# A change to a kernel

A Trainium2 kernel in raw Bass. Each change is traced through the code before it is run; then its result is given, and at the end why.

## The inputs

From the reference program:

~~~python
D_MODEL = 2048
BATCH = 1
SEQ = 256
DEPTH = 1
DEC_BATCH = 8
DEC_SEQ = 1
PAST_LEN = 2048
PAGE_SIZE = 128
D_MIX = D_MODEL
D_HGRN = D_MIX // 2
HGRN_DK = 128
HGRN_DV = 128
HGRN_HEADS = D_HGRN // HGRN_DV
D_FORGET = HGRN_HEADS * HGRN_DK
D_POOL = D_MIX - D_HGRN
POOL_WINDOWS = (2, 4, 8, 16)
N_POOL = len(POOL_WINDOWS)
D_PG = D_POOL // N_POOL
POOL_BUF = max(POOL_WINDOWS) - 1
D_IN = 2 * D_FORGET + 2 * D_HGRN + D_POOL
D_FF = -(-(8 * D_MODEL) // (3 * 256)) * 256
PLE_DIM = 256
CHUNK = 16
EPS = 1e-6
kernel_name = "hymba_hgrn2_multiscale_pool_decoder"
_drawn_inputs = setup_inputs
def setup_inputs(seed: int = 0) -> dict:
    key = jax.random.key(seed)
    ks = jax.random.split(key, 20)
    f32 = jnp.float32
    def nrm(k, shape, scale):
        return jax.random.normal(k, shape, f32) * scale
    def gain(k, shape):
        return 1.0 + 0.02 * jax.random.normal(k, shape, f32)
    return {
        'x_prompt': nrm(ks[0], (BATCH, SEQ, D_MODEL), 1.0),
        'x_sample': nrm(ks[1], (DEC_BATCH, DEC_SEQ, D_MODEL), 1.0),
        'state_hgrn': nrm(ks[2], (DEPTH, DEC_BATCH, HGRN_HEADS, HGRN_DK, HGRN_DV), 0.5),
        'state_pool': nrm(ks[3], (DEPTH, DEC_BATCH, POOL_BUF, D_POOL), 1.0),
        'p_prompt': nrm(ks[4], (DEPTH, BATCH, SEQ, PLE_DIM), 1.0),
        'p_sample': nrm(ks[5], (DEPTH, DEC_BATCH, DEC_SEQ, PLE_DIM), 1.0),
        'g_mix': gain(ks[6], (DEPTH, D_MODEL)),
        'w_in': nrm(ks[7], (DEPTH, D_MODEL, D_IN), D_MODEL ** -0.5),
        'lb_logits': nrm(ks[8], (DEPTH, D_FORGET), 0.5),
        'g_head': gain(ks[9], (DEPTH, HGRN_DV)),
        'w_pool': nrm(ks[10], (DEPTH, N_POOL, D_PG, D_PG), D_PG ** -0.5),
        'pool_scale': gain(ks[11], (DEPTH, D_POOL)),
        'w_out': nrm(ks[12], (DEPTH, D_MIX, D_MODEL), D_MIX ** -0.5),
        'g_ffn': gain(ks[13], (DEPTH, D_MODEL)),
        'w_gate_up': nrm(ks[14], (DEPTH, D_MODEL, 2 * D_FF), D_MODEL ** -0.5),
        'w_down': nrm(ks[15], (DEPTH, D_FF, D_MODEL), D_FF ** -0.5),
        'w_ple': nrm(ks[16], (DEPTH, PLE_DIM, D_MODEL), PLE_DIM ** -0.5),
        'g_ple': gain(ks[17], (DEPTH, D_MODEL)),
        'w_ple_gate': nrm(ks[18], (DEPTH, D_MODEL, D_MODEL), D_MODEL ** -0.5),
        'g_final': gain(ks[19], (D_MODEL,)),
    }
def setup_inputs(seed=0):
    import zlib
    import numpy as np
    out = dict(_drawn_inputs(seed))
    spreads = {}
    factors = {'g_head': 7.106, 'pool_scale': 5.444, 'g_ffn': 4.746, 'g_ple': 7.438, 'g_final': 2.91}
    for name, (base, spread) in spreads.items():
        noise = np.random.default_rng([zlib.crc32(name.encode()), seed]).standard_normal(out[name].shape)
        drawn = base * np.exp(spread * noise) if base else spread * noise
        out[name] = __import__('jax').numpy.asarray(drawn.astype(out[name].dtype))
    for name, factor in factors.items():
        out[name] = (out[name] * factor).astype(out[name].dtype)
    return out
~~~

## The kernel

This version passes the check below. Parts that the changes do not touch are left out, as marked.

~~~python
from contextlib import ExitStack
import numpy as np
import concourse.bass as bass
from concourse import mybir
ALU = mybir.AluOpType
ACT = mybir.ActivationFunctionType
F32 = mybir.dt.float32
F16 = mybir.dt.float16
U8 = mybir.dt.uint8
P = 128
D = 2048
KT = D // P
SEQ = 256
NSAMP = 8
TOK = SEQ + NSAMP
HEADS = 8
# ... lines 17 to 22 left out
DFF = 5632
FT = DFF // P
EPS = 1e-6
LEVELS = 8
COLS = 512
BLOCK_KT = 2
TPG = COLS // P
RAW_SLOTS = 4
HL_SLOTS = 8
AHEAD = 4
WSCALE = 1024.0
NSCALE = 8.0
HSCALE = 0.25
# ... lines 36 to 38 left out
C_H = 1.0 / (WSCALE * HSCALE)
# ... lines 40 to 43 left out
VEC_AT = {}
# ... lines 45 to 48 left out
    def __init__(self, prev, groups, bpg, closed=False, vstep=None, after_pad=0, dmas=1,
                 narrow=False, by_block=False, tpg=TPG):
        self.dmas, self.narrow = dmas, narrow
        self.groups, self.bpg, self.closed, self.after_pad = groups, bpg, closed, after_pad
# ... lines 53 to 66 left out
    def block(self, i, j):
        return i * self.bpg + (self.b0 + j)
    def raw_slot(self, j):
        return (self.v0 + j) % RAW_SLOTS
    def hl_slot(self, j, half=0):
        return (self.v0 + half * self.vstep + j) % HL_SLOTS
# ... lines 73 to 95 left out
for _ in range(OUT_GROUPS - 1):
# ... lines 97 to 99 left out
for _ in range(OUT_GROUPS):
# ... lines 101 to 103 left out
S_FFN = Stage(S_FFN0, DFF // 256 - 1, 8, by_block=True)
S_DOWN = Stage(S_FFN, D // 256, FT // 4, vstep=FT // 4 + 1, by_block=True, tpg=2)
S_GATE = Stage(S_DOWN, 4, 8, after_pad=1, narrow=True)
NBLOCKS = S_GATE.b_end
SIG_FFN = 6 * TPG
SIG_GATE = SIG_FFN + 2 * (DFF // 256)
IN_COLS = (0, 2, 4, 1, 3, 5, 6, 7, 8, 9)
IN_KIND = ("q", "f", "v", "q", "f", "v", "g", "g", "u", "u")
IN_HALF = (0, 0, 0, 1, 1, 1, 0, 1, 0, 1)
IN_GATED = (0, 1, 3, 4, 6, 7)
IN_BLOCKS = S_IN.b_end
# ... lines 115 to 121 left out
X_TURN_AT, X_LOAD_AT, PT_AT, CONST_AT = 42, 16, 16, 8
# ... lines 123 to 141 left out
JOBS = [("xs", "dve"), ("xq", "dve"), ("vec", "dve")]
JOBS += [(f"n1_{k}", "dve") for k in range(KT)]
for _b in range(MIX_END):
    if _b == PT_AT:
        JOBS += [(f"pt_{k}", "dve") for k in range(2)]
    for _c in range(QUADS):
# ... lines 148 to 170 left out
    if _b == BUF_AT:
        JOBS += [("sb", "dve")]
    if _b in U_LAST_AT:
        JOBS += [(f"ut_{U_LAST_AT.index(_b)}", "act")]
    if _b == OSS_AT:
        JOBS += [("oss", "dve")]
    if _b in O_MIX_AT:
        JOBS += [(f"ot_{O_MIX_AT.index(_b)}", "dve")]
JOBS += [("hs", "dve"), ("hb", "dve"), ("es", "dve")]
# ... lines 180 to 188 stand in the diff
def job_value(name):
    return JOB[name] + 1
def drained_value(n):
    return sum(e == JOBS[n][1] for _, e in JOBS[:n + 1])
def drain_of(name):
    return JOBS[JOB[name]][1], drained_value(JOB[name])
def build(nc, io):
    with ExitStack() as ctx:
        def sb(name, shape, dt=F32):
            return ctx.enter_context(nc.sbuf_tensor(name, shape, dt))
        def sem(name):
            return ctx.enter_context(nc.semaphore(name))
        raw = sb("raw", [P, RAW_SLOTS, BLOCK_KT * COLS])
        hl = sb("hl", [P, 2, HL_SLOTS * BLOCK_KT * COLS], F16)
        hi, lo = (hl[:, n, :].rearrange("p (s c) -> p s c", s=HL_SLOTS) for n in range(2))
# ... lines 204 to 206 left out
        big = sb("big", [P, 6 * HEADS * TOK])
        hid = sb("hid", [P, KT * TOK])
        n_hi = nrm[:, 0:KT * TOK // 2].bitcast(F16).rearrange("p (k t) -> p k t", t=TOK)
        n_lo = nrm[:, KT * TOK // 2:].bitcast(F16).rearrange("p (k t) -> p k t", t=TOK)
# ... lines 211 to 214 left out
        e_all = xe[:, 0:KT * TOK].rearrange("p (k t) -> p k t", t=TOK)
        h_all = hid[:, :].rearrange("p (k t) -> p k t", t=TOK)
# ... lines 217 to 229 left out
        ple_tok = big[:, 3 * D:3 * D + 2 * PLE].rearrange("p (a d) -> p a d", a=2)
        ple_smp = big[0:NSAMP, 3 * D + 2 * PLE:3 * D + 3 * PLE]
        vec_rows = big[0:NVEC, 3 * D + 3 * PLE:3 * D + 3 * PLE + P]
        junk = big[:, 4 * D:5 * D]
        masks_f = big[:, 5 * D:5 * D + MASKS]
        spare = xe[:, KT * TOK:]
        comb = spare[:, 0:2 * TOK]
        comb2 = comb.rearrange("p (a t) -> p a t", a=2)
        u2 = spare[:, 2 * TOK:2 * TOK + HALF_T]
# ... lines 239 to 245 stand in the diff
        k_end_tok = mix[:, 1536:2560].rearrange("p (h a d) -> p h a d", h=4, a=2)
        v_tok = mix[:, 2560:3584].rearrange("p (h a v) -> p h a v", h=4, a=2)
        kv_smp = xe[:, 0:512].bitcast(F16).rearrange("p (s h j d) -> p s h j d", s=2, h=2, j=2)
        buf_tok = xe[0:NSAMP * POOL_BUF, 1024:2048]
        WPAD = 16
        win = [xe[:, 2048 + 544 * n:2592 + 544 * n].rearrange("p (h t) -> p h t", h=2) for n in range(2)]
# ... lines 252 to 266 left out
        gate_t = sb("gate_t", [P, TPG, TOK])
        a32 = sb("a32", [P, 2, TOK])
        tg32 = sb("tg32", [P, 2, TOK])
        ident = sb("ident", [P, P])
        ones = sb("ones", [P, P])
# ... lines 272 to 282 left out
        ss = sb("ss", [P, 3])
        rs = sb("rs", [P, 3])
        rt = sb("rt", [P, HEADS * 2])
        ss_o = sb("ss_o", [P, HEADS, 2])
        rs_o = sb("rs_o", [P, HEADS, 2])
        o_smp = sb("o_smp", [P, HEADS, NSAMP])
        o_sq = sb("o_sq", [P, HEADS, NSAMP])
        o_ms = sb("o_ms", [P, HEADS, NSAMP])
        pt_hi = sb("pt_hi", [P, 2, TOK], F16)
# ... lines 292 to 298 stand in the diff
        xs_sq = mix[:, 0:KT * NSAMP].rearrange("p (k b) -> p k b", b=NSAMP)
        xs_n = mix[:, KT * NSAMP:2 * KT * NSAMP].rearrange("p (k b) -> p k b", b=NSAMP)
        xs_ssq = mix[:, 2 * KT * NSAMP:2 * KT * NSAMP + NSAMP]
        idle16 = hi[:, HL_SLOTS - 1, 0:TOK]
        acc = ctx.enter_context(nc.psum_tensor("acc", [P, TPG, 512], F32))
        wrk = ctx.enter_context(nc.psum_tensor("wrk", [P, JOB_BANKS, 512], F32))
# ... lines 305 to 317 left out
        landed = [sem(f"landed{s}") for s in range(RAW_SLOTS)]
        hi_done, lo_done, used = sem("hi_done"), sem("lo_done"), sem("used")
        acc_done, acc_free = sem("acc_done"), sem("acc_free")
        gate_ready = sem("gate_ready")
        job_done = sem("job_done")
        drained = {"act": sem("drained_act"), "dve": sem("drained_dve")}
        x_in = [sem("x_in0"), sem("x_in1"), sem("x_in_smp")]
        id_in, c_in, v_in, p_in, buf_in = sem("id_in"), sem("c_in"), sem("v_in"), sem("p_in"), sem("buf_in")
        state_in = [sem("state_in0"), sem("state_in1")]
        state_out = [sem("state_out0"), sem("state_out1")]
        stored, buf_stored = sem("stored"), sem("buf_stored")
        const_ready, idle_ready, xq_ready, ns_ready = sem("const_ready"), sem("idle_ready"), sem("xq_ready"), sem("ns_ready")
        xs_ready, ns_hi = sem("xs_ready"), sem("ns_hi")
        x_blk_in, masks_ready, x_ready = sem("x_blk_in"), sem("masks_ready"), sem("x_ready")
        sq_ready, mean_ready, rstd_ready, xn_ready = sem("sq_ready"), sem("mean_ready"), sem("rstd_ready"), sem("xn_ready")
        n_hi_ready, n_ready, n_odd = sem("n_hi_ready"), sem("n_ready"), sem("n_odd")
        q16_ready, s_hi_ready, s_lo_ready = sem("q16_ready"), sem("s_hi_ready"), sem("s_lo_ready")
        lev_ready, tot_ready, zero_ready = sem("lev_ready"), sem("tot_ready"), sem("zero_ready")
        sf_out = sem("sf_out")
        pool_ready, pd_hi_ready, pd_ready = sem("pool_ready"), sem("pd_hi_ready"), sem("pd_ready")
        mix_tmp, mix_hi, mix_ready = sem("mix_tmp"), sem("mix_hi"), sem("mix_ready")
        chain = sem("chain")
# ... lines 340 to 346 stand in the diff
            sem(n) for n in ("t_ready", "sum_ready", "p1_ready", "up_chain", "ff_hi_ready"))
        down_sums, down_p1, h_ready, nh_ready = (sem(n) for n in ("down_sums", "down_p1", "h_ready", "nh_ready"))
        half_done = sem("half_done")
        named = {"used": used, "acc_done": acc_done}
        def ntmp(k):
            return (a32, tg32)[k % 4 // 2][:, k % 2, :]
        def y_bank(eng, name):
            eng.wait_ge(job_done, job_value(name))
            return wrk[:, JOB[name] % JOB_BANKS, :]
        def y_cols(c):
            return slice(Y_GROUPS[c][0] * P, (Y_GROUPS[c][-1] + 1) * P)
        def wait_tile(eng, st, i, n, j=0):
            name, value = st.tile_done(i, n, j)
            eng.wait_ge(named[name], value)
        def rows(ap):
            return ap.rearrange("o (k p) n -> p (o k) n", p=P)
        w_in, w_out, w_ple, w_down, w_gate = (rows(io[n]) for n in ("w_in", "w_out", "w_ple", "w_down", "w_ple_gate"))
        w_gu = io["w_gate_up"].rearrange("o (k p) (s n) -> p (o k) s n", p=P, s=2)
        w_pool = io["w_pool"].rearrange("o g (k p) n -> p (o g) k n", p=P)
        block = ctx.enter_context(nc.Block())
        @block.sync
        def _(sp):
            def load(st, i, j, src, first=False):
                if not first:
                    sp.wait_ge(lo_done, st.block(i, j) - st.raw_before(i, j) + 1)
                s = st.raw_slot(j)
                dst = raw[:, s, :]
                if st.dmas == 2:
                    dst = dst.rearrange("p (k s n) -> p k s n", k=BLOCK_KT, s=2)
                    for half in range(2):
                        sp.dma_start(dst[:, :, half, :], src[:, :, half, :]).then_inc(landed[s], 16)
# ... lines 378 to 382 left out
                sp.dma_start(dst, src).then_inc(landed[s], 16)
# ... lines 384 to 389 left out
            sp.dma_start(x_tok[:, 0, :], io["x_prompt"][0, 0:P, :]).then_inc(x_in[0], 16)
            sp.dma_start(x_tok[:, 1, :], io["x_prompt"][0, P:SEQ, :]).then_inc(x_in[1], 16)
# ... lines 392 to 410 left out
            with sp.Fori(0, S_DOWN.groups) as i:
                for j in range(S_DOWN.bpg):
                    load(S_DOWN, i, j, w_down[:, 4 * j:4 * j + 4, bass.ds(i * 256, 256)])
            for j in range(8):
                load(S_GATE, 0, j, std(w_gate)(0, j))
            with sp.Fori(1, S_GATE.groups - 1) as i:
                for j in range(8):
# ... lines 418 to 433 stand in the diff
            sp.wait_ge(state_out[1], 16 * PAIRS)
        @block.gpsimd
        def _(pool):
            def load_state(h):
                pool.dma_start(state[:, h % 2, :, :], io["state_hgrn"][0, :, h, :, :].rearrange("b d v -> d b v"))\
                    .then_inc(state_in[h % 2], 16)
            for name, n in VEC_ROWS:
                at = VEC_AT[name][0]
                src = io[name].rearrange("a (k p) -> (a k) p", p=P) if name != "g_final" else \
                    io[name].rearrange("(k p) -> k p", p=P)
                pool.dma_start(vec_rows[at:at + n, :], src).then_inc(v_in, 16)
            pool.wait_ge(x_in[1], 16)
            pool.dma_start(rcnt[:], io["c_rcnt"]).then_inc(c_in, 16)
            pool.dma_start(win_sel[:], io["c_win"]).then_inc(c_in, 16)
            pool.dma_start(ple_tok, io["p_prompt"][0, 0].rearrange("(a p) d -> p a d", p=P)).then_inc(p_in, 16)
            pool.dma_start(ple_smp, io["p_sample"][0, :, 0, :]).then_inc(p_in, 16)
            pool.wait_ge(lo_done, 8)
            load_state(0)
            load_state(1)
            pool.wait_ge(drained["dve"], drain_of(f"n1_{KT - 1}")[1])
            pool.dma_start(buf_tok, io["state_pool"][0].rearrange("b j c -> (b j) c")).then_inc(buf_in, 16)
# ... lines 455 to 462 left out
            def x_blocks(ns):
                for n in ns:
                    m, q = n // 4, n % 4
                    pool.wait_ge(lo_done, X_LOAD_AT + AHEAD + 2 * n // 3)
                    src = io["x_prompt"][0, 32 * m:32 * m + 32, :].rearrange("r (k q f) -> r k q f", q=4, f=32)
# ... lines 468 to 492 left out
        def _(act):
            def split(st, i, j, half=0):
                act.wait_ge(landed[st.raw_slot(j)], 16 * st.landed(i, j))
                b = st.block(i, j)
                if not (isinstance(b, int) and b < HL_SLOTS):
                    act.wait_ge(used, b - st.hl_before(i, j) + 1)
                nc.scalar.activation(hi[:, st.hl_slot(j, half), :], raw[:, st.raw_slot(j), :], ACT.Copy,
                                     scale=WSCALE).then_inc(hi_done, 1)
            def gates(st, i, ns, c, j=0, reuse=False):
                for n in ns:
                    if reuse:
                        act.wait_ge(acc_free, st.tile(i, n) - (TPG - 1))
                    wait_tile(act, st, i, n, j)
                    if st is S_IN and IN_KIND[i] == "f":
                        head, tail, smp = pieces(gate_t[:, n, :])
                        nc.scalar.activation(head, acc[:, n, 0:P], ACT.Sigmoid, scale=c)
                        nc.scalar.activation(backwards(tail), acc[:, n, P:SEQ], ACT.Sigmoid, scale=c)
                        nc.scalar.activation(smp, acc[:, n, SEQ:TOK], ACT.Sigmoid, scale=c).then_inc(gate_ready, 1)
                        continue
                    nc.scalar.activation(gate_t[:, n, :], acc[:, n, 0:TOK], ACT.Sigmoid, scale=c).then_inc(gate_ready, 1)
# ... lines 513 to 526 left out
            def wait_job(name):
                act.wait_ge(job_done, job_value(name))
# ... lines 529 to 733 left out
            def next_high(i):
                act.wait_ge(h_ready, i + 1)
                at = bass.ds(i * 2, 2)
                nc.scalar.activation(n_hi[:, at, :], h_all[:, at, :], ACT.Copy, scale=HSCALE).then_inc(nh_ready, 1)
            def down_group(i, half, nxt, first=False):
                split(S_DOWN, i, 4, half)
                if first:
                    ff_high(S_FFN.groups)
                    split(S_DOWN, i, 5, half)
                    act.wait_ge(mean_ready, 5)
                    nc.scalar.activation(rstd_bc, rstd_bc, ACT.Sqrt).then_inc(rstd_ready, 1)
# ... lines 745 to 754 left out
                if not first:
                    act.wait_ge(used, S_DOWN.block(i, S_DOWN.bpg - 1) + (1 if nxt is S_DOWN else 0))
                    nc.scalar.activation(comb[:, 0:HALF_T], banks[half].p1, ACT.Copy).then_inc(down_p1, 1)
# ... lines 758 to 762 left out
            down_group(S_DOWN.groups - 2, 0, S_DOWN)
            down_group(S_DOWN.groups - 1, 1, S_GATE)
            act.wait_ge(e_ready, KT)
            group(S_GATE, 0, lambda: gates(S_GATE, 0, range(TPG), C_H), between=lambda: next_high(S_DOWN.groups - 1))
            with act.Fori(1, S_GATE.groups - 1) as i:
                group(S_GATE, i, lambda: gates(S_GATE, i, range(TPG), C_H, reuse=True))
            last = S_GATE.groups - 1
# ... lines 770 to 801 stand in the diff
            stt, ts, tt = nc.vector.scalar_tensor_tensor, nc.vector.tensor_scalar, nc.vector.tensor_tensor
            def link(ins):
                if isinstance(ins, str):
                    dve.wait_ge(drained["dve"], drain_of(ins)[1])
                    return
                links[0] += 1
                ins.then_inc(chain, 1)
                dve.wait_ge(chain, links[0])
            def split(st, i, j, half=0):
                dve.wait_ge(hi_done, st.block(i, j) + 1)
                stt(lo[:, st.hl_slot(j, half), :], raw[:, st.raw_slot(j), :], WSCALE, hi[:, st.hl_slot(j, half), :],
                    ALU.mult, ALU.subtract).then_inc(lo_done, 1)
# ... lines 814 to 824 left out
            def wait_job(name):
                dve.wait_ge(job_done, job_value(name))
            def newton(r, v, tmp):
                link(stt(tmp, r, -0.5, r, ALU.mult, ALU.mult))
                link(tt(tmp, tmp, v, ALU.mult))
                return stt(r, tmp, 1.5, r, ALU.add, ALU.mult)
            def token_rstd(name, n):
                ts(ss[:, 0:2], bank(name)[:, 0:2], 1.0 / D, EPS, ALU.mult, ALU.add)
                link(drain(ts(ss[0:NSAMP, 2:3], bank(name)[0:NSAMP, 2:3], 1.0 / D, EPS, ALU.mult, ALU.add), name))
# ... lines 834 to 841 left out
            def drain(ins, name):
                ins.then_inc(drained["dve"], 1)
                return name
            def bank(name):
                return wrk[:, JOB[name] % JOB_BANKS, :]
# ... lines 847 to 872 left out
            def v(name):
                at, n = VEC_AT[name]
# ... lines 875 to 878 left out
            def x_scaled(a, c):
                cols = slice(c * COLS, (c + 1) * COLS)
# ... lines 881 to 928 left out
            def one(x, i, n=0):
                return x[:, bass.ds(i * TPG + n, 1)]
            def tile_of(x, i, n):
                return one(x, i, n).rearrange("p a t -> p (a t)")
# ... lines 933 to 1346 left out
            def next_low(i):
                dve.wait_ge(nh_ready, i + 1)
                at = bass.ds(i * 2, 2)
# ... lines 1350 to 1367 left out
            def down_group(i, half, nxt, first=False):
                def sums(u, f):
# ... lines 1370 to 1422 left out
                stt(h, comb2, C_FF, h, ALU.mult, ALU.add).then_inc(h_ready, 1)
# ... lines 1424 to 1430 left out
            def gate_tile(i, n, summed=True):
                dve.wait_ge(gate_ready, i * TPG + (SIG_GATE + n + 1))
                h = tile_of(h_all, i, n)
                stt(tg32[:, 0, :], gate_t[:, n, :], one(g_ple, i, n), tile_of(e_all, i, n),
                    ALU.mult, ALU.mult).then_inc(acc_free, 1)
                dve.wait_ge(acc_free, S_GATE.tile(i, n) + 1)
                tt(h, h, tg32[:, 0, :], ALU.add).then_inc(gate_chain, 1)
                dve.wait_ge(gate_chain, (i * TPG + n) * 3 + 1)
                tt(h_sq, h, h, ALU.mult).then_inc(gate_chain, 1)
                if summed:
                    dve.wait_ge(gate_chain, (i * TPG + n) * 3 + 2)
                    tt(h_ssq, h_ssq, h_sq, ALU.add).then_inc(gate_chain, 1)
            def evac_gate(i):
                for n in range(TPG):
                    gate_tile(i, n)
            at, n = VEC_AT["g_ple"]
            g_ple = vec[:, at:at + n]
            gf = VEC_AT["g_final"][0]
            g_fin = vec[:, gf:gf + KT]
# ... lines 1450 to 1456 stand in the diff
            with dve.Fori(1, S_GATE.groups - 1) as i:
                group(S_GATE, i, lambda: evac_gate(i), between=lambda n: gained(i - 1) if n == 5 else None)
            last_gate = S_GATE.groups - 1
# ... lines 1460 to 1498 stand in the diff
            def first_block(small):
                for kk in range(BLOCK_KT):
                    pe.wait_ge(drained["dve"], drain_of(f"n1_{kk}")[1])
                    for n in range(TPG):
                        out, cols = acc[:, n, 0:TOK], slice(kk * COLS + n * P, kk * COLS + (n + 1) * P)
                        mm(out, hi[:, 0, cols], n_hi[:, kk, :], start=kk == 0, stop=False)
                        mm(out, hi[:, 0, cols], n_lo[:, kk, :], start=False, stop=False)
                        last = mm(out, lo[:, 0, cols], n_hi[:, kk, :], start=False, stop=False)
                        if kk:
                            next(small, None)
# ... lines 1509 to 1516 stand in the diff
                    small = woven(j) if woven else iter(())
                    narrow = st.one_tile(i)
                    if st is S_IN and j == 0 and i == 0:
                        first_block(small)
                        continue
                    for n in (j // 2,) if narrow else range(TPG):
                        if j == 0 or st.closed or (narrow and j % 2 == 0):
                            t = st.tile(i, n, j)
                            if st is S_IN and IN_KIND[i - 1] == "f":
                                pe.wait_ge(gate_ready, TPG * IN_GATED.index(i - 1) + n + 1)
                            elif sigmoid_frees:
                                pe.wait_ge(gate_ready, t - (S_GATE.t0 - SIG_GATE) - (TPG - 1))
                            elif not (isinstance(t, int) and t < TPG):
                                pe.wait_ge(acc_free, t - (TPG - 1))
                        out = acc[:, n, 0:TOK]
                        for kk in range(8 if narrow else BLOCK_KT):
                            at, kt = layout(j, n, kk) if layout else (kk * COLS + n * P, BLOCK_KT * j + kk)
                            if narrow:
                                at, kt = kk * P, 8 * (j % 2) + kk
                            wh = hi[:, st.hl_slot(j), at:at + P]
                            wl = lo[:, st.hl_slot(j), at:at + P]
                            first = kk == 0 and (j == 0 or st.closed)
                            final = kk == BLOCK_KT - 1 and (j == st.bpg - 1 or st.closed)
                            if narrow:
                                first, final = kk == 0 and j % 2 == 0, kk == 7 and j % 2 == 1
                            mm(out, wh, x_hi[:, kt, :], start=first, stop=False)
                            next(small, None)
                            mm(out, wh, x_lo[:, kt, :], start=False, stop=False)
                            next(small, None)
                            last = mm(out, wl, x_hi[:, kt, :], start=False, stop=final)
                            if narrow:
                                if kk == 7:
                                    last.then_inc(used, 1)
                            elif kk == BLOCK_KT - 1:
                                if n == TPG - 1:
                                    last.then_inc(used, 1)
                                elif final:
                                    last.then_inc(acc_done, 1)
                            next(small, None)
                    for _ in small:
                        pass
            def job(name):
                n = JOB[name]
                if n >= JOB_BANKS:
                    pe.wait_ge(drained[JOBS[n - JOB_BANKS][1]], drained_value(n - JOB_BANKS))
                return wrk[:, n % JOB_BANKS, :]
# ... lines 1563 to 1619 left out
            def sample_kv(p):
                pe.wait_ge(kv4_ready, p // 2 + 1)
                out = job(f"kv_{p}").bitcast(F16)
                for n in range(8):
                    at = 16 * (p % 2) + 4 * (n % 4)
# ... lines 1625 to 1834 left out
            def corrections(b, slot, s, q, x_hi, x_lo, kt, t, begin, end, done, n):
# ... lines 1836 to 1844 left out
                for out, left, right, ready in ((b.p2, w(0, 1), r(1, 0), 0), (b.p4, w(1, 1), rs_(3), 0),
# ... lines 1846 to 1850 left out
                    for a in range(2):
                        mm(out, left(0, a), right(1, a), start=begin and a == 0 and out is b.p1, stop=False,
                           skip_group_check=True)
                        last = mm(out, left(1, a), right(0, a), start=False, stop=end and a == 1, skip_group_check=True)
                return last
            def ffn_block(i, j):
                pe.wait_ge(lo_done, S_FFN.block(i, j) + 1)
                slot, up, jj = S_FFN.hl_slot(j), j // 4, j % 4
                fast = up and j // 2 - 2 in FAST_PAIRS
                for m in range(2):
# ... lines 1861 to 1865 left out
                    for kk in range(4):
                        at, kt = kk * 256 + m * P, 4 * jj + kk
                        wh, wl = hi[:, slot, at:at + P], lo[:, slot, at:at + P]
                        mm(out, wh, n_hi[:, kt, :], start=jj == 0 and kk == 0, stop=False, skip_group_check=bool(up))
                        if not fast:
                            mm(out, wh, n_lo[:, kt, :], start=False, stop=False, skip_group_check=bool(up))
                            last = mm(out, wl, n_hi[:, kt, :], start=False, stop=jj == 3 and kk == 3,
                                      skip_group_check=bool(up))
# ... lines 1874 to 1887 left out
            def down_block(i, half, j, plain, final=False):
# ... lines 1889 to 1893 left out
                slot, b = S_DOWN.hl_slot(j, half), last_banks if final else banks[half]
                fast = not plain and any(j - a in (0, 1) for a in DOWN_PAIRS)
                end = j == S_DOWN.bpg - 1
                for m in range(2):
                    out = (b.a, b.b)[m][:, 0:TOK]
                    for kk in range(4):
                        at, kt = kk * 256 + m * P, 4 * j + kk
                        wh, wl = hi[:, slot, at:at + P], lo[:, slot, at:at + P]
# ... lines 1902 to 1926 left out
            down_group(S_DOWN.groups - 1, 1, final=True)
            def y_transposes(c):
                ks = Y_GROUPS[c]
                pe.wait_ge(hg_ready, ks[-1] + 1)
                for a in range(2):
                    out = job(f"yp_{c}_{a}")
                    for n, k in enumerate(ks):
                        last = nc.tensor.transpose(out[:, n * P:(n + 1) * P], h_all[:, k, a * P:(a + 1) * P], ident[:])
# ... lines 1935 to 1972 stand in the diff
_OUTS = [("y_prompt", (1, SEQ, D)), ("y_sample", (NSAMP, 1, D)), ("new_hgrn_prompt", (1, 1, HEADS, DK, P)),
         ("new_pool_prompt", (1, 1, POOL_BUF, 1024)), ("new_hgrn_sample", (1, NSAMP, HEADS, DK, P)),
         ("new_pool_sample", (1, NSAMP, POOL_BUF, 1024))]
def _constants():
    s, t = np.arange(P)[:, None], np.arange(P)[None, :]
    masks = [s == t]
# ... lines 1979 to 1991 left out
def kernel(**inputs):
# ... lines 1993 to 1995 left out
    arrays, io = {}, {}
    given = {n: np.ascontiguousarray(inputs[n]) for n in _INS} | _constants()
    for name, a in given.items():
        arrays[f"in_{name}_dram"] = a
        io[name] = nc.dram_tensor(f"in_{name}_dram", a.shape, mybir.dt.from_np(a.dtype), kind="ExternalInput").ap()
    for name, shape in _OUTS:
        io[name] = nc.dram_tensor(f"out_{name}_dram", shape, F32, kind="ExternalOutput").ap()
# ... lines 2003 to 2005 left out
~~~

## The check

Each version is built for the chip and then run in the instruction-level simulator with its race detector on. The run must end, and the outputs must be finite and agree with the reference within bounds. A version can fail by a data race, a semaphore race, a deadlock, NaN or inf, wrong values, a read of memory that it has not written, or a refusal by the build. The simulator fills memory that was never written with NaN and refuses most reads of bytes that still belong to an earlier tile.

## Change 1, to the kernel above

~~~diff
--- before.py
+++ after.py
@@ -180,9 +180,12 @@
 Y_GROUPS = (range(0, 4), range(4, 8), range(8, 12))
 Y_AT = (1, 3, 5)
 for _c in range(3):
-    JOBS += [(f"yp_{_c}_0", "dve"), (f"yp_{_c}_1", "act"), (f"yq_{_c}", "dve")]
-JOBS += [("ya", "dve"), ("ys", "dve"), ("yp_3_0", "dve"), ("yp_3_1", "act"), ("yq_3", "act")]
-Y_LATE, Y_CUT = 12 * P, 6 * P
+    JOBS += [(f"yp_{_c}_0", "dve"), (f"yp_{_c}_1", "act")]
+JOBS += [("ya", "dve"), ("yp_3_1", "act"), ("yq", "act"), ("yb", "dve"), ("yp_3_0", "act")]
+Y_LATE, Y_CUT, Y_EARLY = 12 * P, 6 * P, 8 * P
+LATE_TILES = (2, 3)
+LATE_COLS, LAST_COLS = slice(P, TOK), slice(0, P)
+SUMS_BEHIND, LAST_TURNS_BEHIND = 30, 8
 JOB = {name: n for n, (name, _) in enumerate(JOBS)}
 JOB_BANKS = 4
 MASKS = P + 2 * (P - 2)
@@ -239,7 +242,7 @@
         e_sq, e_ssq = (spare[:, 660 + n * TOK:660 + (n + 1) * TOK] for n in range(2))
         x_blk = big[:, 4 * HEADS * TOK:4 * HEADS * TOK + KT * SEQ].rearrange("p (k t) -> p k t", t=SEQ)
         y_tok = big[:, 0:2 * D].rearrange("p (a d) -> p a d", a=2)
-        y_smp = big[0:NSAMP, 2 * D:3 * D]
+        h_smp, y_smp = (big[:, 2 * D + n * P:2 * D + (n + 1) * P] for n in range(2))
         pd_hi = big[:, 0:HEADS * TOK // 2].bitcast(F16).rearrange("p (k t) -> p k t", t=TOK)
         pd_lo = big[:, HEADS * TOK // 2:HEADS * TOK].bitcast(F16).rearrange("p (k t) -> p k t", t=TOK)
         scores = mix[:, 0:1536].rearrange("p (a h t) -> p a h t", a=3, h=4)
@@ -292,7 +295,7 @@
         pt_lo = sb("pt_lo", [P, 2, TOK], F16)
         h_sq, h_ssq = a32[:, 0, :], a32[:, 1, :]
         k_pack = a32[:].rearrange("p a t -> p (a t)")[:, 0:4 * P].rearrange("p (h t) -> p h t", h=4)
-        rstd_bc = gate_t[:, TPG - 1, :]
+        rstd_bc, smp_sums = gate_t[:, TPG - 1, :], gate_t[:, 0, 0:P]
         diag, diag_smp = tg32[:, 0, 0:SEQ], tg32[0:NSAMP, 1, 0:NSAMP]
         ss10, rs10, nt10 = (gate_t[:, n, 0:2 + NSAMP] for n in range(3))
         sq_act, sq_dve = gate_t[:, 3, 0:2], gate_t[:, 3, 8:10]
@@ -340,7 +343,8 @@
         esum_ready, hsq_ready, diag_ready = sem("esum_ready"), sem("hsq_ready"), sem("diag_ready")
         out_chain, ffn_chain, down_chain, gate_chain = (sem(n) for n in ("out_chain", "ffn_chain", "down_chain", "gate_chain"))
         e_rstd, e_ready, osq_ready, kv4_ready, xn_bc, rs_final = sem("e_rstd"), sem("e_ready"), sem("osq_ready"), sem("kv4_ready"), sem("xn_bc"), sem("rs_final")
-        y_scaled_dve, y_scaled_act = sem("y_scaled_dve"), sem("y_scaled_act")
+        y_scaled = sem("y_scaled")
+        tail_acc, tail_sig, tail_chain, hg_part = sem("tail_acc"), sem("tail_sig"), sem("tail_chain"), sem("hg_part")
         rs0_ready, xn_act, packed = sem("rs0_ready"), sem("xn_act"), sem("packed")
         ff_ready, hg_ready, xn_o = sem("ff_ready"), sem("hg_ready"), sem("xn_o")
         t_ready, sum_ready, p1_ready, up_chain, ff_hi_ready = (
@@ -418,16 +422,17 @@
                     load(S_GATE, i, j, std(w_gate)(i, j))
             for j in range(8):
                 load(S_GATE, S_GATE.groups - 1, j, one_tile(w_gate)(S_GATE.groups - 1, j))
-            for n, cols in enumerate((slice(0, Y_CUT), slice(Y_CUT, D))):
-                sp.wait_ge(y_scaled_dve, n + 1)
-                if n == 1:
-                    sp.wait_ge(drained["dve"], drain_of("yp_3_0")[1])
+            sp.wait_ge(y_scaled, 1)
+            sp.dma_start(io["y_prompt"][0, P:SEQ, 0:Y_EARLY], y_tok[:, 1, 0:Y_EARLY]).then_inc(stored, 16)
+            sp.wait_ge(y_scaled, 2)
+            sp.wait_ge(drained["act"], drain_of("yp_3_1")[1])
+            sp.dma_start(io["y_prompt"][0, P:SEQ, Y_EARLY:], y_tok[:, 1, Y_EARLY:]).then_inc(stored, 16)
+            sp.wait_ge(drained["act"], drain_of("yq")[1])
+            sp.dma_start(io["y_sample"].rearrange("b o (k d) -> (b o k) d", d=P), y_smp).then_inc(stored, 16)
+            for n, cols in enumerate((slice(0, Y_CUT), slice(Y_CUT, Y_LATE))):
+                sp.wait_ge(y_scaled, 3 + n)
                 sp.dma_start(io["y_prompt"][0, 0:P, cols], y_tok[:, 0, cols]).then_inc(stored, 16)
-            sp.wait_ge(y_scaled_dve, 3)
-            sp.wait_ge(drained["act"], drain_of("yq_3")[1])
-            sp.dma_start(io["y_sample"][:, 0, :].rearrange("b (c d) -> b c d", c=4), y_smp.rearrange("b (c d) -> b c d", c=4))\
-                .then_inc(stored, 16)
-            sp.wait_ge(stored, 16 * 5)
+            sp.wait_ge(stored, 16 * 6)
             sp.wait_ge(buf_stored, 16 * 3)
             sp.wait_ge(sf_out, 16 * QUADS)
             sp.wait_ge(state_out[0], 16 * PAIRS)
@@ -770,32 +775,35 @@
             def y_taken(c):
                 nc.scalar.activation(y_tok[:, 1, y_cols(c)], y_bank(act, f"yp_{c}_1")[:, 0:len(Y_GROUPS[c]) * P], ACT.Copy)\
                     .then_inc(drained["act"], 1)
+            def late_sigmoid(n, cols, value):
+                act.wait_ge(tail_acc, value)
+                nc.scalar.activation(gate_t[:, n, cols], acc[:, n, cols], ACT.Sigmoid, scale=C_H).then_inc(tail_sig, 1)
             split(S_GATE, last, 4)
             split(S_GATE, last, 5)
             y_taken(0)
             gates(S_GATE, last, (0,), C_H, reuse=True)
             split(S_GATE, last, 6)
+            split(S_GATE, last, 7)
             y_taken(1)
             gates(S_GATE, last, (1,), C_H, reuse=True)
-            split(S_GATE, last, 7)
             y_taken(2)
-            gates(S_GATE, last, (2, 3), C_H, reuse=True)
+            late_sigmoid(2, LATE_COLS, 1)
+            late_sigmoid(3, LATE_COLS, 2)
             act.wait_ge(mean_ready, 6)
-            nc.scalar.activation(rs[:], rs[:], ACT.Sqrt).then_inc(rstd_ready, 1)
+            nc.scalar.activation(rs[:, 1:3], rs[:, 1:3], ACT.Sqrt).then_inc(rstd_ready, 1)
+            late_sigmoid(2, LAST_COLS, 3)
             act.wait_ge(rs_final, 1)
-            act.wait_ge(drained["act"], drain_of("yp_2_1")[1])
-            for n, cols in enumerate((slice(0, Y_CUT), slice(Y_CUT, Y_LATE))):
-                nc.scalar.activation(y_tok[:, 1, cols], y_tok[:, 1, cols], ACT.Copy, scale=rs[:, 1:2])\
-                    .then_inc(y_scaled_act, 1)
-                if n == 1:
-                    nc.scalar.activation(y_tok[:, 1, Y_LATE:], y_bank(act, "yp_3_1"), ACT.Copy, scale=rs[:, 1:2])\
-                        .then_inc(drained["act"], 1)
-                    act.wait_ge(drained["act"], drain_of("yp_3_1")[1])
-                    cols = slice(Y_CUT, D)
-                act.wait_ge(y_scaled_act, n + 1)
-                act.dma_start(io["y_prompt"][0, P:SEQ, cols], y_tok[:, 1, cols]).then_inc(stored, 16)
-            nc.scalar.activation(y_smp[:, Y_LATE:], y_bank(act, "yq_3")[0:NSAMP, :], ACT.Copy, scale=rs[0:NSAMP, 2:3])\
+            nc.scalar.activation(y_tok[:, 1, Y_LATE:], y_bank(act, "yp_3_1"), ACT.Copy, scale=rs[:, 1:2])\
                 .then_inc(drained["act"], 1)
+            nc.scalar.activation(y_smp, y_bank(act, "yq")[:, 0:P], ACT.Copy, scale=rs[:, 2:3]).then_inc(drained["act"], 1)
+            late_sigmoid(3, LAST_COLS, 4)
+            act.wait_ge(mean_ready, 7)
+            nc.scalar.activation(rs[:, 0:1], rs[:, 0:1], ACT.Sqrt).then_inc(rstd_ready, 1)
+            act.wait_ge(rs_final, 2)
+            nc.scalar.activation(y_tok[:, 0, Y_LATE:], y_bank(act, "yp_3_0"), ACT.Copy, scale=rs[:, 0:1])\
+                .then_inc(drained["act"], 1)
+            act.wait_ge(drained["act"], drain_of("yp_3_0")[1])
+            act.dma_start(io["y_prompt"][0, 0:P, Y_LATE:], y_tok[:, 0, Y_LATE:]).then_inc(stored, 16)
         @block.vector
         def _(dve):
             links = [0]
@@ -1450,7 +1458,7 @@
             def gained(i, ns=range(TPG)):
                 for n in ns:
                     dve.wait_ge(gate_chain, (i * TPG + n) * 3 + 2)
-                    h = tile_of(h_all, i, n)
+                    h = tile_of(h_all, i, n)[:, 0:SEQ]
                     ts(h, h, one(g_fin, i, n), None, ALU.mult).then_inc(hg_ready, 1)
             group(S_GATE, 0, lambda: (dve.wait_ge(e_ready, KT), evac_gate(0)),
                   between=lambda n: next_low(S_DOWN.groups - 1) if n == 1 else None)
@@ -1460,39 +1468,66 @@
             def y_taken(c):
                 n = len(Y_GROUPS[c]) * P
                 drain(nc.vector.tensor_copy(y_tok[:, 0, y_cols(c)], y_bank(dve, f"yp_{c}_0")[:, 0:n]), f"yp_{c}_0")
-                drain(nc.vector.tensor_copy(y_smp[:, y_cols(c)], y_bank(dve, f"yq_{c}")[0:NSAMP, 0:n]), f"yq_{c}")
+            def late_tile(n, cols, sig, at, summed):
+                dve.wait_ge(tail_sig, sig)
+                h, t, sq = tile_of(h_all, last_gate, n)[:, cols], tg32[:, 0, cols], h_sq[:, cols]
+                stt(t, gate_t[:, n, cols], one(g_ple, last_gate, n), tile_of(e_all, last_gate, n)[:, cols],
+                    ALU.mult, ALU.mult).then_inc(tail_chain, 1)
+                dve.wait_ge(tail_chain, at + 1)
+                tt(h, h, t, ALU.add).then_inc(tail_chain, 1)
+                dve.wait_ge(tail_chain, at + 2)
+                tt(sq, h, h, ALU.mult).then_inc(tail_chain, 1)
+                if summed:
+                    dve.wait_ge(tail_chain, at + 3)
+                    tt(h_ssq[:, cols], h_ssq[:, cols], sq, ALU.add).then_inc(tail_chain, 1)
+            def late_gain(n, toks):
+                h = tile_of(h_all, last_gate, n)[:, toks]
+                ts(h, h, one(g_fin, last_gate, n), None, ALU.mult).then_inc(hg_part, 1)
+            def late_rstd(name, at, n, cols, value):
+                v, r = ss[:, cols], rs[:, cols]
+                wait_job(name)
+                link(drain(ts(v, bank(name)[:, 0:n], 1.0 / D, EPS, ALU.mult, ALU.add), name))
+                nc.vector.reciprocal(r, v).then_inc(mean_ready, 1)
+                dve.wait_ge(rstd_ready, at)
+                newton(r, v, rt[:, 0:n]).then_inc(rs_final, 1)
+                dve.wait_ge(rs_final, value)
+            def scaled(a, cols):
+                ts(y_tok[:, a, cols], y_tok[:, a, cols], rs[:, a:a + 1], None, ALU.mult).then_inc(y_scaled, 1)
             split(S_GATE, last_gate, 4)
             gained(last_gate - 1)
             split(S_GATE, last_gate, 5)
             y_taken(0)
             gate_tile(last_gate, 0)
             split(S_GATE, last_gate, 6)
+            split(S_GATE, last_gate, 7)
             gained(last_gate, (0,))
             y_taken(1)
             gate_tile(last_gate, 1)
-            split(S_GATE, last_gate, 7)
             gained(last_gate, (1,))
             y_taken(2)
-            gate_tile(last_gate, 2)
-            gained(last_gate, (2,))
-            gate_tile(last_gate, 3, summed=False)
-            ssp = rt[:, 8:11]
-            wait_job("ya")
-            ts(ssp[:, 0:2], bank("ya")[:, 0:2], 1.0 / D, EPS, ALU.mult, ALU.add)
-            link(drain(ts(ssp[0:NSAMP, 2:3], bank("ya")[0:NSAMP, 2:3], 1.0 / D, EPS, ALU.mult, ALU.add), "ya"))
-            gained(last_gate, (3,))
-            wait_job("ys")
-            stt(ss[:, 0:2], bank("ys")[:, 0:2], 1.0 / D, ssp[:, 0:2], ALU.mult, ALU.add)
-            link(drain(stt(ss[0:NSAMP, 2:3], bank("ys")[0:NSAMP, 2:3], 1.0 / D, ssp[0:NSAMP, 2:3], ALU.mult, ALU.add), "ys"))
-            nc.vector.reciprocal(rs[:], ss[:]).then_inc(mean_ready, 1)
-            dve.wait_ge(rstd_ready, 7)
-            newton(rs[:], ss[:], rt[:, 0:3]).then_inc(rs_final, 1)
-            dve.wait_ge(rs_final, 1)
-            dve.wait_ge(drained["dve"], drain_of("yq_2")[1])
-            for cols in (slice(0, Y_CUT), slice(Y_CUT, Y_LATE)):
-                ts(y_tok[:, 0, cols], y_tok[:, 0, cols], rs[:, 0:1], None, ALU.mult).then_inc(y_scaled_dve, 1)
-            drain(ts(y_tok[:, 0, Y_LATE:], y_bank(dve, "yp_3_0"), rs[:, 0:1], None, ALU.mult), "yp_3_0")
-            ts(y_smp[:, 0:Y_LATE], y_smp[:, 0:Y_LATE], rs[0:NSAMP, 2:3], None, ALU.mult).then_inc(y_scaled_dve, 1)
+            dve.wait_ge(gate_chain, (last_gate * TPG + 2) * 3)
+            late_tile(2, LATE_COLS, 1, 0, True)
+            late_tile(3, LATE_COLS, 2, 4, False)
+            dve.wait_ge(tail_chain, 7)
+            both = [x[:, SEQ:TOK].unsqueeze(2).to_broadcast([P, NSAMP, KT]) for x in (h_ssq, h_sq)]
+            tt(smp_sums.rearrange("p (b k) -> p b k", k=KT), both[0], both[1], ALU.add).then_inc(tail_chain, 1)
+            late_gain(2, slice(P, SEQ))
+            dve.wait_ge(tail_chain, 6)
+            late_gain(3, slice(P, SEQ))
+            tt(h_smp.rearrange("p (b k) -> p b k", k=KT), h_all[:, :, SEQ:TOK].rearrange("p k b -> p b k"),
+               g_fin.unsqueeze(1).to_broadcast([P, NSAMP, KT]), ALU.mult).then_inc(hg_part, 1)
+            late_rstd("ya", 7, 2, slice(1, 3), 1)
+            dve.wait_ge(drained["act"], drain_of("yp_2_1")[1])
+            scaled(1, slice(0, Y_EARLY))
+            scaled(1, slice(Y_EARLY, Y_LATE))
+            late_tile(2, LAST_COLS, 3, 8, True)
+            late_gain(2, LAST_COLS)
+            late_tile(3, LAST_COLS, 4, 12, False)
+            late_gain(3, LAST_COLS)
+            late_rstd("yb", 8, 1, slice(0, 1), 2)
+            dve.wait_ge(drained["dve"], drain_of("yp_2_0")[1])
+            scaled(0, slice(0, Y_CUT))
+            scaled(0, slice(Y_CUT, Y_LATE))
         @block.tensor
         def _(pe):
             mm = nc.tensor.matmul
@@ -1509,8 +1544,8 @@
                 last.then_inc(used, 1)
                 for _ in small:
                     pass
-            def stream(st, i, x_hi, x_lo, ready=None, layout=None, sigmoid_frees=False, woven=None):
-                for j in range(st.bpg):
+            def stream(st, i, x_hi, x_lo, ready=None, layout=None, sigmoid_frees=False, woven=None, blocks=None):
+                for j in range(blocks or st.bpg):
                     pe.wait_ge(lo_done, st.block(i, j) + 1)
                     if ready:
                         ready(j)
@@ -1935,38 +1970,77 @@
                         if k == ks[-1]:
                             last.then_inc(job_done, 1)
                         yield
-                out = job(f"yq_{c}")
-                for n, k in enumerate(ks):
-                    last = nc.tensor.transpose(out[0:NSAMP, n * P:(n + 1) * P], h_all[:, k, SEQ:TOK], ident[:])
-                last.then_inc(job_done, 1)
-                yield
             stream(S_GATE, 0, n_hi, n_lo, ready=lambda j: pe.wait_ge(n_ready, KT // 2 + 2 * j + 2))
             with pe.Fori(1, S_GATE.groups - 1) as i:
                 stream(S_GATE, i, n_hi, n_lo, sigmoid_frees=True)
-            stream(S_GATE, S_GATE.groups - 1, n_hi, n_lo, sigmoid_frees=True,
+            last_gate = S_GATE.groups - 1
+            stream(S_GATE, last_gate, n_hi, n_lo, sigmoid_frees=True, blocks=2 * LATE_TILES[0],
                    woven=lambda j: y_transposes(Y_AT.index(j)) if j in Y_AT else iter(()))
-            def square_sums(name, src, done):
-                out = job(name)
-                pe.wait_ge(gate_chain, done)
-                for n in range(3):
-                    m = P if n < 2 else NSAMP
-                    last = mm(out[0:m, n:n + 1], src[:, n * P:n * P + m], ones[:, 0:1], start=True, stop=True)
-                last.then_inc(job_done, 1)
-            def late_y(out, a, ks):
-                rows, toks = (P, slice(a * P, (a + 1) * P)) if a < 2 else (NSAMP, slice(SEQ, TOK))
+            def late_pass(n, cols, small):
+                out = acc[:, n, cols]
+                for j in (2 * n, 2 * n + 1):
+                    pe.wait_ge(lo_done, S_GATE.block(last_gate, j) + 1)
+                    if cols is LATE_COLS and j == 2 * n:
+                        pe.wait_ge(gate_ready, SIG_GATE + (last_gate - 1) * TPG + n + 1)
+                    for kk in range(8):
+                        kt, slot = 8 * (j % 2) + kk, S_GATE.hl_slot(j)
+                        wh, wl = hi[:, slot, kk * P:(kk + 1) * P], lo[:, slot, kk * P:(kk + 1) * P]
+                        begin = cols is LATE_COLS and j == 2 * n and kk == 0
+                        end = j == 2 * n + 1 and kk == 7
+                        mm(out, wh, n_hi[:, kt, cols], start=begin, stop=False, skip_group_check=True)
+                        next(small, None)
+                        mm(out, wh, n_lo[:, kt, cols], start=False, stop=False, skip_group_check=True)
+                        next(small, None)
+                        last = mm(out, wl, n_hi[:, kt, cols], start=False, stop=end, skip_group_check=True)
+                        if not end:
+                            next(small, None)
+                last.then_inc(tail_acc, 1)
+                for _ in small:
+                    pass
+            def behind(n, small):
+                for _ in range(n):
+                    yield
+                yield from small
+            def late_sums():
+                out = job("ya")
+                pe.wait_ge(tail_chain, 8)
+                for src in (h_ssq, h_sq):
+                    mm(out[:, 0:1], src[:, P:SEQ], ones[:, 0:1], start=src is h_ssq, stop=src is h_sq)
+                mm(out[:, 1:2], smp_sums, ones[:, 0:1], start=True, stop=True).then_inc(job_done, 1)
+                yield
+                out = job("yp_3_1")
+                for n, k in enumerate(range(12, 16)):
+                    if k >= 14:
+                        pe.wait_ge(hg_part, k - 13)
+                    last = nc.tensor.transpose(out[:, n * P:(n + 1) * P], h_all[:, k, P:SEQ], ident[:])
+                    if k == 15:
+                        last.then_inc(job_done, 1)
+                    yield
+                pe.wait_ge(hg_part, 3)
+                nc.tensor.transpose(job("yq")[:, 0:P], h_smp, ident[:]).then_inc(job_done, 1)
+                yield
+            late_pass(2, LATE_COLS, y_transposes(2))
+            late_pass(3, LATE_COLS, iter(()))
+            late_pass(2, LAST_COLS, behind(SUMS_BEHIND, late_sums()))
+            sums, turns = job("yb"), job("yp_3_0")
+            def last_turns(ks):
                 for k in ks:
-                    last = nc.tensor.transpose(out[0:rows, (k - 12) * P:(k - 11) * P], h_all[:, k, toks], ident[:])
-                return last
-            square_sums("ya", h_ssq, (KT - 1) * 3)
-            pe.wait_ge(hg_ready, KT - 1)
-            late = [job(f"yp_3_{a}") for a in range(2)]
-            for a in range(2):
-                late_y(late[a], a, range(12, 15))
-            square_sums("ys", h_sq, (KT - 1) * 3 + 2)
-            pe.wait_ge(hg_ready, KT)
-            for a in range(2):
-                late_y(late[a], a, (15,)).then_inc(job_done, 1)
-            late_y(job("yq_3"), 2, range(12, 16)).then_inc(job_done, 1)
+                    last = nc.tensor.transpose(turns[:, (k - 12) * P:(k - 11) * P], h_all[:, k, 0:P], ident[:])
+                    if k == 15:
+                        last.then_inc(job_done, 1)
+                    yield
+            pe.wait_ge(hg_ready, KT - 2)
+            late_pass(3, LAST_COLS, behind(LAST_TURNS_BEHIND, last_turns((12, 13))))
+            pe.wait_ge(tail_chain, 12)
+            mm(sums[:, 0:1], h_ssq[:, LAST_COLS], ones[:, 0:1], start=True, stop=False)
+            pe.wait_ge(hg_part, 4)
+            for _ in last_turns((14,)):
+                pass
+            pe.wait_ge(tail_chain, 15)
+            mm(sums[:, 0:1], h_sq[:, LAST_COLS], ones[:, 0:1], start=False, stop=True).then_inc(job_done, 1)
+            pe.wait_ge(hg_part, 5)
+            for _ in last_turns((15,)):
+                pass
 _INS = ["x_prompt", "x_sample", "state_hgrn", "state_pool", "p_prompt", "p_sample", "g_mix", "w_in", "lb_logits",
         "g_head", "w_pool", "pool_scale", "w_out", "g_ffn", "w_gate_up", "w_down", "w_ple", "g_ple", "w_ple_gate",
         "g_final"]
~~~

### Trace

1. Hunks, in order.
 - JOBS: the `yq_c` jobs go. After `yp_2_1` come `ya`, `yp_3_1`, `yq`, `yb`, `yp_3_0`.
 - `h_smp` and `y_smp` become [128,128] tiles at big 4096 and 4224. `smp_sums` is gate_t[:,0,0:128].
 - Semaphores: `y_scaled`, `tail_acc`, `tail_sig`, `tail_chain` and `hg_part` are added, two are removed.
 - Sync: six final stores instead of five.
 - ScalarE: split 7 moves earlier; sigmoids of tiles 2 and 3 come in column halves.
 - VectorE: `gained` covers cols 0:256; `late_tile`, `late_gain`, `late_rstd` and `scaled` are new.
 - TensorE: the last stream has 4 blocks, then four `late_pass` calls with woven transposes and sums.

2. Jobs and wrk banks. Count from `yp_0_0` = 0 (relative bank 0): `yp_2_0` is 4 (0), `yp_2_1` 5 (1), `ya` 6 (2), `yp_3_1` 7 (3), `yq` 8 (0), `yb` 9 (1), `yp_3_0` 10 (2). The reuse waits in `job` are `ya` on `yp_1_0`, `yp_3_1` on `yp_1_1`, `yq` on `yp_2_0`, `yb` on `yp_2_1`, `yp_3_0` on `ya`. The `job_done` increments come in that order: the three in `late_sums`, then the `h_sq` matmul for `yb`, then k == 15 for `yp_3_0`. ScalarE drains `yp_2_1`, `yp_3_1`, `yq`, `yp_3_0` in list order; VectorE drains `yp_2_0`, `ya`, `yb` in list order. The counts agree.

3. VectorE chain. `S_GATE.groups` is 4, so `last_gate` is 3. `gate_chain` is awaited at (12+2)*3 = 42, and tiles 0 to 13 give 14*3 = 42. `late_tile(2, LATE_COLS, 1, 0, True)` gives tail_chain 1..4; tile 3 with at = 4 gives 5..7; `smp_sums` gives 8. With at = 8 come 9..12, with at = 12 come 13..15. Every at + 1 wait sits on the right count. Could tile 3's `sq` overwrite h_sq while tile 2's sum reads it? The wait for 5 includes increment 4, so no.

4. Gains. Does `late_gain` overwrite h before its square is read? For the late columns 7 has been awaited. For `late_gain(2, LAST_COLS)`, the wait for 11 inside `late_tile` (at + 3) covers the square. For tile 3 `LAST_COLS`, `summed=False`, so nothing awaits 15 before `late_gain(3, LAST_COLS)`. That is a write after a read on one engine. The square comes ahead of the gain in program order; VectorE is a strict FIFO, and the skill's VectorE page names only same-engine read-after-write as unsafe. The gain reads h written by the add, awaited at 14. The bytes are therefore likely right, though no semaphore orders square and gain. The printed `gained` does wait for its square (`* 3 + 2`), so this is a small residual risk if the detector wants a semaphore for WAR too.

5. Comparison within printed code: `newton` ends with `stt(r, tmp, 1.5, r, ...)`, in place. The old and new `y_taken(0)` give no WAR pair. A printed pair does exist: in `gate_tile` with `summed=True`, the next tile's `stt(tg32...)` follows the previous add (read of tg32), which is covered by a wait. So the printed code gives no uncovered example; FIFO order is what the closure rests on.

6. Samples. `gained` now leaves cols 256:264 alone; `h_smp` multiplies all 16 tiles by `g_fin` in (b k) order. Tiles 14 and 15 have their adds awaited by 6. `smp_sums` column b*16+k holds sample b's sum per partition, so the matmul with `ones` puts that sum on row b*16+k. `rs[:, 2:3]` then fits the transposed `h_smp`, and the store `(b o k) d` has the same row order. Both broadcasts are plain free-dimension reads of equal shape [128,8,16].

7. `hg_part`: 1 and 2 for the late gains, 3 for `h_smp`, 4 and 5 for the last. TensorE awaits k-13 = 1, 2, then 3, 4, 5. Who covers k = 12, 13 in `late_sums`, where no `hg_ready` wait stands? `pe.wait_ge(tail_chain, 8)` follows those gains on VectorE's FIFO. The printed `token_rstd` relies on the same completion order: its first `ts` has no increment and only the second is linked.

8. rstd. mean_ready goes to 6 then 7, rstd_ready to 7 then 8, rs_final to 1 then 2. The first pass uses `ss[:, 1:3]` from `ya` cols 0:2, the second `ss[:, 0:1]` from `yb`. All written before being read.

9. Written bits in acc. The `LATE_COLS` pass starts with `begin` true at kk = 0, which clears the whole 2 KiB bank's bits (the Trainium skill, PSUM page). Cols 0:128 stay clear, so the `LAST_COLS` pass with start=False overwrites at first touch and accumulates after. Both column ranges come out right.

10. gate_t and acc reuse. `late_pass` awaits SIG_GATE + 8 + n + 1, equal to the old `sigmoid_frees` value. `late_sigmoid` has no `acc_free` wait; its `tail_acc` comes from TensorE after lo_done of last-group block 4, whose VectorE split follows the whole group 2 evacuation. The old reads of gate_t[:,2] and [:,3] are done.

11. acc bank 2. TensorE's `late_pass(2, LAST_COLS, ...)` writes acc[:,2,0:128]; ScalarE's `late_sigmoid(2, LATE_COLS, 1)` reads acc[:,2,128:264]. Is there an order? The first `tail_chain` wait comes after 31 matmuls (`SUMS_BEHIND` = 30), and `lo_done` was met earlier. So no semaphore orders them. The bytes are disjoint, but the PSUM page makes bank × quadrant the unit of collision. By time, the sigmoid can start at tail_acc 1, with `y_taken(2)` fed early in the pass before, and takes about 0.3 µs. TensorE spends 48 matmuls of 136 columns on bank 3 meanwhile, nearly 3 µs. They do not meet on the expected schedule. Bank 3 is safe: its second pass follows tail_chain 8, thus tail_sig 2. The sigmoids of `LAST_COLS` follow the final matmul into their bank.

12. Deadlock. TensorE in `late_sums` needs tail_chain 8 and hg_part 3, all before VectorE's wait for `ya`. ScalarE's wait for mean_ready 6 needs `ya` only. tail_sig 3 needs tail_acc 3 and rstd work already supplied. `yp_3_0` needs the drain of `ya`, done without later TensorE work. Split 7 needs slots freed by group 2 and raw space freed by split 3. No cycle.

13. Stores. Sync issues 2+1+2, ScalarE 1: 16*6 fits. y_scaled 1..4 come from VectorE alone; the late columns await their drains. `used` is not raised in the last passes, and no printed instruction awaits it beyond tile 1.

14. Weighing. Counts, values and banks close. The riskiest new access is the TensorE write into bank 2 beside the split sigmoid; disjoint columns and the bank 3 pass between keep them apart in bytes and time, not by semaphore. If the detector orders whole banks, a data race comes first, with the uncovered WAR of step 4 behind it. The forecast leans to a pass.

Verdict before the run: it passes the check (chance of passing: 62 in 100).

### Result

The version failed with a data race.

~~~text
PsumBankConflict: PSUM bank conflict (core 0): PE WRITE(acc) and the earlier Activation READ(acc) both use PSUM bank 2, partitions 0-31, and nothing orders them: the earlier instruction is Activation instruction #776 and engine PE is only synchronized with Activation instructions through #772.
Prior Instruction I-2272 : ACT Activation wait:S[tail_acc]>=1 out=[dt.float32@gate_t_set+656:[[1056, 128], [1, 136]]] in=[dt.float32@acc_set+1152:[[2048, 128], [1, 136]], 0, 0.00390625, 0] func=ActivationFunctionType.Sigmoid  update:S[tail_sig]++1
Current Instruction I-11914 :  PE Matmult wait:S[lo_done]>=411 out=[dt.float32@acc_set+1024:[[2048, 128], [1, 128]]] in=[dt.float16@nrm_set:[[8448, 128], [1, 128]], dt.float16@hl_set+2048:[[16384, 128], [1, 128]]] start_tensor_calc=False stop_tensor_calc=False tile_size=(128, 128) tile_position=(0, 0) 
~~~

## Trying a fix

Step 11 found this. Activation #776 is `late_sigmoid(2, LATE_COLS, 1)`, reading bank 2; PE I-11914 opens `late_pass(2, LAST_COLS, ...)`. Its `lo_done` wait leaves PE at #772. The pass needs `tail_sig` >= 1 first; `tail_chain` 8 already orders bank 3.

~~~diff
--- before.py
+++ after.py
@@ -2022,4 +2022,5 @@
             late_pass(2, LATE_COLS, y_transposes(2))
             late_pass(3, LATE_COLS, iter(()))
+            pe.wait_ge(tail_sig, 1)
             late_pass(2, LAST_COLS, behind(SUMS_BEHIND, late_sums()))
             sums, turns = job("yb"), job("yp_3_0")
~~~

`tail_sig` 1 completes the bank 2 read before the pass writes that bank. The sigmoid needs only `tail_acc` 1 and `yp_2_1`, both supplied by the first late pass, so no cycle arises. Later `tail_sig` increments follow the counted one on ScalarE. No count changes. The remaining risk is the square and gain of step 4, or a hidden fault in the left-out lines. Chance of passing: 87 in 100.

The patched version passed the check.

The pass confirms that the `tail_sig` 1 wait orders the two accesses to bank 2 in the simulator; the patched version was not run on a chip. It cures the fault and keeps the column split, giving up only the freedom to start the second tile 2 pass beside that sigmoid. A wait inside `late_pass` would also serve. "Needs only" omits earlier ScalarE work such as split 7.

## Why change 1 failed

The deciding rule comes from the PSUM page and the message: accesses of two engines to one bank and quadrant must be ordered, even on disjoint columns. Before the change each tile of the last group was finished before its one whole-width sigmoid, and TensorE did not write that `acc` bank again. By the page an actual overlap on a chip raises `PSUM_COLLISION` and mostly wrong reads. Whether it occurs depends on timing (not run).

The trace in hindsight. Step 11 wrote "So no semaphore orders them", then excused the pair by a time estimate. Its count of 48 matmuls is right, but an expected duration is no order. It left open whether the check goes by whole banks, although the PSUM page it cited makes bank and quadrant the unit. Step 14 then ranked this as conditional and leaned to a pass. The waits printed in `late_pass` and the place of `behind(SUMS_BEHIND, late_sums())` already showed the missing order.

Step 1 is also wrong: sync has five final stores, where it had three, and ScalarE has one, as step 13 counts. Step 4's worry, `late_gain(3, LAST_COLS)` after an unawaited square, stands unchanged in the patched version, so this check did not object to it.

To carry over. When a PSUM tile is split by columns so that one engine reads one part while TensorE fills the other, look for an order by semaphores between them per bank and quadrant, direct or through another engine as for bank 3. Neither disjoint columns nor an estimated gap of microseconds is such an order.
